# A change to a kernel

A Trainium2 kernel in Tile. Each change is traced through the code before it is run; then its result is given, and at the end why.

## The inputs

From the reference program:

~~~python
D_MODEL = 2048
BATCH = 1
SEQ = 256
DEPTH = 1
HEAD_DIM = 128
NORM_EPS = 1e-6
SB_HEADS = 8
SB_WIDTH = SB_HEADS * HEAD_DIM
SB_BLOCK = 128
CONV_WIDTH = 1024
CONV_KERNEL = 31
SGU_WIDTH = 1024
SGU_GROUPS = 8
SGU_CHUNK = 128
DIL_PATTERNS = ((128, 1), (512, 4), (2048, 16))
DIL_NGROUPS = 3
DIL_SLOTS = 8
DIL_WIDTH = DIL_SLOTS * HEAD_DIM
DIL_BLOCK = 128
N_BRANCH = 4
BRANCH_WIDTH = 1024
IN_SIZES = (SB_WIDTH, SB_WIDTH, SB_WIDTH, SB_WIDTH,
            CONV_WIDTH, CONV_WIDTH, CONV_WIDTH,
            SGU_WIDTH, SGU_WIDTH, SGU_WIDTH,
            DIL_NGROUPS * DIL_WIDTH, DIL_NGROUPS * DIL_WIDTH,
            DIL_WIDTH, DIL_WIDTH)
IN_WIDTH = 18432
kernel_name = "hybrid_sb_conv_sgu_dilated_block"
_first_inputs = setup_inputs
_narrow_inputs = setup_inputs
~~~

The reference program's inputs, by name, type and shape:

~~~text
x: float32 [1, 256, 2048]
norm_g: float32 [1, 2048]
w_in: float32 [1, 2048, 18432]
conv_w: float32 [1, 31, 1024]
conv_b: float32 [1, 1024]
conv_ln_g: float32 [1, 1024]
conv_ln_b: float32 [1, 1024]
sgu_ln_g: float32 [1, 1024]
sgu_ln_b: float32 [1, 1024]
sgu_w: float32 [1, 8, 128, 128]
sgu_b: float32 [1, 8, 128]
w_branch: float32 [1, 4, 1024, 2048]
w_gate: float32 [1, 2048, 8192]
b_gate: float32 [1, 8192]
w_out: float32 [1, 2048, 2048]
final_g: float32 [2048]
~~~

## The kernel

This version passes the check below.

~~~python
from contextlib import ExitStack
import numpy as np
import concourse.bass as bass
import concourse.tile as tile
from concourse import mybir
from concourse._compat import with_exitstack
F32 = mybir.dt.float32
F32R = mybir.dt.float32r
AF = mybir.ActivationFunctionType
ALU = mybir.AluOpType
AX = mybir.AxisListType
P = 128
S = 256
D = 2048
KD = D // P
BW = 1024
KB = BW // P
NH = 8
TAPS = 31
EPS = 1e-6
SCALE = 128 ** -0.5
NEG = -1.0e30
SPLIT_AHEAD = 300
CONV_BEHIND = 100
OFF = dict(a_q=0, a_k=1024, a_v=2048, a_g=3072, b_a=4096, b_b=5120, b_g=6144,
           c_u=7168, c_v=8192, c_g=9216, d_q=10240, d_k=13312, d_v=16384, d_g=17408)
BRANCH = dict(a=0, b=1, c=2, d=3)
def weight_plan():
    plan = []
    def t(name, i):
        plan.append(("in", OFF[name] // P + i))
    def n(name):
        for c in range(2):
            for q in range(4):
                plan.append(("inN", OFF[name] // 512 + c, q))
    def gate(b):
        for i in range(8):
            plan.append(("gate", BRANCH[b] * 16 + 2 * i))
            plan.append(("gate", BRANCH[b] * 16 + 2 * i + 1))
            plan.append(("br", BRANCH[b], i))
    n("d_v")
    for h in range(0, NH, 2):
        t("d_g", h)
        t("d_g", h + 1)
        for hh in (h, h + 1):
            for g in range(3):
                t("d_q", 8 * g + hh)
                t("d_k", 8 * g + hh)
    for i in range(8):
        t("b_a", i)
        t("b_b", i)
    gate("d")
    n("a_v")
    for h in range(0, NH, 2):
        t("a_g", h)
        t("a_g", h + 1)
        for hh in (h, h + 1):
            t("a_q", hh)
            t("a_k", hh)
    for i in range(8):
        t("b_g", i)
    gate("b")
    n("c_v")
    for i in range(8):
        t("c_u", i)
        t("c_g", i)
    gate("a")
    gate("c")
    for c in range(4):
        for q in range(4):
            plan.append(("out", c, q))
    return plan
C_ID, C_TRI, C_ONE, C_NEGM = 0, 128, 256, 384
C_N = 768
V_NG, V_BG, V_CW, V_CB, V_LG, V_LB = 0, 16, 80, 328, 336, 344
V_N = 352
@with_exitstack
def hybrid_block(ctx: ExitStack, tc, w, x, xT, vec, cst, dmask, sgu_wT, sgu_lg, sgu_lb, sgu_b, final_g, out):
    nc = tc.nc
    V, A, T = nc.vector, nc.scalar, nc.tensor
    cp = ctx.enter_context(tc.tile_pool(name="cst", bufs=1))
    big = ctx.enter_context(tc.tile_pool(name="big", bufs=1))
    y_p = ctx.enter_context(tc.tile_pool(name="y", bufs=2))
    t8_p = ctx.enter_context(tc.tile_pool(name="t8", bufs=3))
    st_p = ctx.enter_context(tc.tile_pool(name="st", bufs=3))
    sp_p = ctx.enter_context(tc.tile_pool(name="sp", bufs=5))
    ev_p = ctx.enter_context(tc.tile_pool(name="ev", bufs=2))
    qk_p = ctx.enter_context(tc.tile_pool(name="qk", bufs=6))
    sc_p = ctx.enter_context(tc.tile_pool(name="sc", bufs=3))
    sm_p = ctx.enter_context(tc.tile_pool(name="sm", bufs=4))
    ps_mm = ctx.enter_context(tc.tile_pool(name="psm", bufs=2, space=bass.MemoryType.PSUM))
    ps_2 = ctx.enter_context(tc.tile_pool(name="ps2", bufs=1, space=bass.MemoryType.PSUM))
    ps_s = ctx.enter_context(tc.tile_pool(name="pss", bufs=2, space=bass.MemoryType.PSUM))
    plan = weight_plan()
    pos = [0]
    def load_weights(expect, pieces=1, between=None):
        i = pos[0]
        assert plan[i] == expect, (plan[i], expect)
        pos[0] += 1
        st = st_p.tile([P, 2048], F32, tag="st", name="st")
        n = 2048 // pieces
        for c in range(pieces):
            nc.sync.dma_start(st[:, c * n:(c + 1) * n], w[i][:, c * n:(c + 1) * n])
            if between is not None:
                between(c)
        return st
    def split(hi, lo, src):
        A.activation(hi, src, AF.Copy)
        V.tensor_sub(lo, src, hi.bitcast(F32))
    def next_weights(expect, his=None, los=None):
        st = load_weights(expect)
        res = []
        for c in range(2):
            hi = his[c] if his else sp_p.tile([P, 1024], F32R, tag="hi", name="hi")[:]
            lo = los[c] if los else sp_p.tile([P, 1024], F32R, tag="lo", name="lo")[:]
            with tc.high_priority(SPLIT_AHEAD):
                split(hi, lo, st[:, c * 1024:(c + 1) * 1024])
            res.append((hi, lo))
        return res
    pending = []
    def later(n, fn):
        pending.append([n, fn])
    def tick():
        due = []
        for e in list(pending):
            e[0] -= 1
            if e[0] <= 0:
                pending.remove(e)
                due.append(e[1])
        for fn in due:
            fn()
    def flush():
        while pending:
            tick()
    vec_sb = cp.tile([P, V_N], F32, name="vec_sb")
    nc.scalar.dma_start(vec_sb[:, 0:V_BG], vec[:, 0:V_BG])
    cst_sb = cp.tile([P, C_N], F32, name="cst_sb")
    warm = sm_p.tile([P, 2], F32, tag="rc", bufs=1, name="warm")
    nc.gpsimd.memset(warm[:], 1.0)
    A.activation(warm[:], warm[:], AF.Copy)
    ident = cst_sb[:, C_ID:C_ID + P]
    tri = cst_sb[:, C_TRI:C_TRI + P]
    ones = cst_sb[:, C_ONE:C_ONE + P]
    negm = cst_sb[:, C_NEGM:C_NEGM + 384]
    def rsqrt(dst, src, n, shape):
        w = shape[1]
        sc = ev_p.tile([P, 2, w], F32, tag="bt" if w == S else f"rs{w}", name="rs")
        vp, sq = sc[:, 0, :], sc[:, 1, :]
        V.tensor_scalar(vp, src, 1.0 / n, EPS, op0=ALU.mult, op1=ALU.add)
        A.activation(sq, vp, AF.Sqrt)
        V.reciprocal(dst, sq)
        if shape[1] == 1:
            V.scalar_tensor_tensor(sq, dst, vp, dst, op0=ALU.mult, op1=ALU.mult)
        else:
            V.tensor_mul(sq, dst, dst)
            V.tensor_mul(sq, sq, vp)
        V.tensor_scalar(sq, sq, -0.5, 1.5, op0=ALU.mult, op1=ALU.add)
        V.tensor_mul(dst, dst, sq)
    xt = big.tile([P, KD, S], F32, tag="m16", name="xt")
    xu = [y_p.tile([P, KD, S], F32R, tag="y", name=f"xu{i}") for i in range(2)]
    xhl = big.tile([P, KD, 2 * S], F32R, tag="xhl", name="xhl")
    rstd = sm_p.tile([P, S], F32, tag="mean", bufs=1, name="rstd")
    rstd_n = cp.tile([P, 2], F32, name="rstd_n")
    def load_x(k, n):
        nc.sync.dma_start(xt[:, k:k + n, :], xT[:, k:k + n, :])
    def norm_g(k):
        return vec_sb[:, V_NG + k:V_NG + k + 1]
    def split_x(k):
        A.activation(xu[0][:, k, :], xt[:, k, :], AF.Copy, scale=norm_g(k))
        V.scalar_tensor_tensor(xu[1][:, k, :], xt[:, k, :], norm_g(k), xu[0][:, k, :].bitcast(F32),
                               op0=ALU.mult, op1=ALU.subtract)
    def make_h():
        nc.sync.dma_start(cst_sb[:], cst)
        red = ev_p.tile([P, 2, S], F32, tag="bt", name="red")
        rd2 = ev_p.tile([P, 2, S], F32, tag="bt", name="rd2")
        for q in range(4):
            if q % 2 == 0:
                xsq = t8_p.tile([P, KB, S], F32, tag="t8", name="xsq")
            part = xsq[:, 4 * (q % 2):4 * (q % 2) + 4, :]
            A.activation(part, xt[:, 4 * q:4 * q + 4, :], AF.Square)
            V.tensor_reduce((red if q < 2 else rd2)[:, q % 2, :], part.rearrange("p k t -> p t k"),
                            axis=AX.X, op=ALU.add)
        V.tensor_add(red[:], red[:], rd2[:])
        pp = ps_2.tile([P, 2, 512], F32, tag="a2", name="pp")
        pst, psn = pp[:, 0, :], pp[:, 1, :]
        T.matmul(pst[:, :S], ones, red[:, 0, :], start=True, stop=False)
        T.matmul(pst[:, :S], ones, red[:, 1, :], start=False, stop=True)
        rsqrt(rstd[:], pst[:, :S], float(D), [P, S])
        for q in range(4):
            for k in range(4 * q, 4 * q + 4):
                V.scalar_tensor_tensor(xt[:, k, :], xt[:, k, :], norm_g(k), rstd[:], op0=ALU.mult, op1=ALU.mult)
            ks = slice(4 * q, 4 * q + 4)
            split(xhl[:, ks, 0:S], xhl[:, ks, S:2 * S], xt[:, ks, :])
        for b in range(2):
            T.matmul(psn[:, b:b + 1], rstd[0:1, b * P:(b + 1) * P], ones[0:1, 0:1], start=True, stop=True)
        V.tensor_copy(rstd_n[:], psn[:, 0:2])
    def mm_t(ps, j, weights, rhs, nk):
        for k in range(nk):
            hi, lo = weights[k // 8]
            o = (k % 8) * P
            def full(start, stop):
                T.matmul(ps[:, j, :], hi[:, o:o + P], rhs[:, k, :], start=start, stop=stop)
            def half():
                T.matmul(ps[:, j, 0:S], lo[:, o:o + P], rhs[:, k, 0:S], start=False, stop=False)
            if k < nk - 1:
                full(k == 0, False)
                half()
            else:
                half()
                full(False, True)
    def unit_t(e0, e1):
        ps = ps_mm.tile([P, 2, 512], F32, tag="mm", name="ps")
        mm_t(ps, 0, next_weights(e0), xhl, KD)
        mm_t(ps, 1, next_weights(e1), xhl, KD)
        tick()
        return ps
    def evac(ps, dst):
        bt = ev_p.tile([P, 2, S], F32, tag="bt", name="bt")
        A.activation(bt[:], ps[:, :, S:2 * S], AF.Copy)
        V.tensor_add(dst, ps[:, :, 0:S], bt[:])
    def ft(name, i):
        return ("in", OFF[name] // P + i)
    def proj_t(e0, e1):
        ps = unit_t(e0, e1)
        dst = qk_p.tile([P, 2, S], F32, tag="qk", name="dst")
        evac(ps, dst[:])
        return dst
    def mm_n(ps, weights, k0, lh, first, last, tbs=(0, 1)):
        for kk in range(4):
            hi, lo = weights[kk // 2]
            o = (kk % 2) * 512
            for tb in tbs:
                st = first and kk == 0
                sp = last and kk == 3
                T.matmul(ps[:, tb, :], lh(k0 + kk, 0, tb), hi[:, o:o + 512], start=st, stop=False)
                T.matmul(ps[:, tb, :], lh(k0 + kk, 0, tb), lo[:, o:o + 512], start=False, stop=False)
                T.matmul(ps[:, tb, :], lh(k0 + kk, 1, tb), hi[:, o:o + 512], start=False, stop=sp)
    def x_lh(k, part, tb):
        return xhl[:, k, part * S + tb * P:part * S + (tb + 1) * P]
    def xu_lh(k, part, tb):
        return xu[part][:, k, tb * P:(tb + 1) * P]
    def first_weights(q, expect):
        if q == 0:
            st = load_weights(expect, 4, lambda c: load_x(2 * c, 2) if c < 2 else None)
        elif q == 1:
            st = load_weights(expect, 2, lambda c: load_x(4 + 4 * c, 4))
        else:
            st = load_weights(expect, 1, lambda c: load_x(12, 4) if q == 2 else None)
        n = 512 if q == 0 else 1024
        res = []
        for c in range(2):
            hi = sp_p.tile([P, 1024], F32R, tag="hi", name="hi")[:]
            lo = sp_p.tile([P, 1024], F32R, tag="lo", name="lo")[:]
            for o in range(0, 1024, n):
                for k in range(n // 512):
                    split_x(4 * q + 2 * c + o // 512 + k)
                split(hi[:, o:o + n], lo[:, o:o + n], st[:, c * 1024 + o:c * 1024 + o + n])
            res.append((hi, lo))
        return res
    def proj_n(name, c, step=None, first=False):
        ps = ps_mm.tile([P, 2, 512], F32, tag="mm", name="psn")
        for q in range(4):
            e = ("inN", OFF[name] // 512 + c, q)
            wts = first_weights(q, e) if first and c == 0 else next_weights(e)
            mm_n(ps, wts, 4 * q, xu_lh if first else x_lh, q == 0, q == 3)
            if q % 2:
                tick()
            if step is not None:
                step()
        if first and c == 0:
            make_h()
        return ps
    def proj_v(name, step=None, first=False):
        v = t8_p.tile([P, 2, BW], F32, tag="t8", name="v")
        for c in range(2):
            ps = proj_n(name, c, step=step, first=first)
            for tb in range(2):
                A.activation(v[:, tb, c * 512:(c + 1) * 512], ps[:, tb, :], AF.Copy,
                             scale=rstd_n[:, tb:tb + 1] if first else 1.0)
        return v
    def new_y():
        return y_p.tile([P, KB, 2 * S], F32R, tag="y", name="y")
    def put_y(y, i, n, src):
        A.activation(y[:, i:i + n, 0:S], src, AF.Copy)
        V.tensor_sub(y[:, i:i + n, S:2 * S], src, y[:, i:i + n, 0:S].bitcast(F32))
    def gate_proj(b, y, first=False, sink=None, step=None):
        bi = BRANCH[b]
        for i in range(8):
            gt = proj_t(("gate", bi * 16 + 2 * i), ("gate", bi * 16 + 2 * i + 1))
            for j in range(2):
                c = V_BG + bi * 16 + 2 * i + j
                A.activation(gt[:, j, :], gt[:, j, :], AF.Sigmoid, bias=vec_sb[:, c:c + 1])
            ps = ps_2.tile([P, 2, 512], F32, tag="a2", name="psy")
            wts = next_weights(("br", bi, i))
            for j in range(2):
                mm_t(ps, j, [wts[j]], y, KB)
            tick()
            m = merged[:, 2 * i:2 * i + 2, :]
            yt = qk_p.tile([P, 2, S], F32, tag="qk", name="yt")
            evac(ps, yt[:])
            if first:
                V.tensor_mul(m, yt[:], gt[:])
            else:
                V.tensor_mul(yt[:], yt[:], gt[:])
                if sink is None:
                    V.tensor_add(m, m, yt[:])
                else:
                    V.tensor_add(yt[:], yt[:], m)
                    sink(i, yt)
            if step is not None:
                step()
    vd = proj_v("d_v", first=True)
    nc.gpsimd.dma_start(vec_sb[:, V_BG:], vec[:, V_BG:])
    dm = big.tile([P, KD, S], F32, tag="m16", name="dm")
    dmv = dm[:].rearrange("p a b -> p (a b)")
    nc.gpsimd.dma_start(dmv[:, 0:1152], dmask)
    yd = new_y()
    def d_head(h, sg):
        e0 = sc_p.tile([P, 3, P], F32, tag="e0", bufs=1, name="e0")
        e1 = sc_p.tile([P, 3, S], F32, tag="e1", bufs=1, name="e1")
        sm = sm_p.tile([P, 16], F32, tag="sm", name="sm")
        def scores(g, qk, qs):
            s = ps_s.tile([P, 512], F32, tag="s", name="s")
            T.matmul(s[:, 0:P], qk[:, 0, 0:P], qk[:, 1, 0:P], start=True, stop=True)
            qh, ql, kh, kl = qs[0][:, 0, P:S], qs[1][:, 0, P:S], qs[0][:, 1, :], qs[1][:, 1, :]
            T.matmul(s[:, P:P + S], qh, kh, start=True, stop=False)
            T.matmul(s[:, P:P + S], qh, kl, start=False, stop=False)
            T.matmul(s[:, P:P + S], ql, kh, start=False, stop=True)
            V.tensor_tensor_reduce(e0[:, g, :], s[:, 0:P], dmv[:, g * P:(g + 1) * P], 1.0, -3.0e38,
                                   op0=ALU.add, op1=ALU.max, accum_out=sm[:, g:g + 1])
            V.tensor_tensor_reduce(e1[:, g, :], s[:, P:P + S], dmv[:, 384 + g * S:384 + (g + 1) * S], 1.0, -3.0e38,
                                   op0=ALU.add, op1=ALU.max, accum_out=sm[:, 3 + g:4 + g])
            if g == 2:
                softmax()
        def softmax():
            V.tensor_reduce(sm[:, 6:8], sm[:, 0:6].rearrange("p (b g) -> p b g", b=2), axis=AX.X, op=ALU.max)
            V.tensor_scalar(sm[:, 8:10], sm[:, 6:8], -SCALE, None, op0=ALU.mult)
            for b, e in enumerate((e0, e1)):
                A.activation(e[:], e[:], AF.Exp, bias=sm[:, 8 + b:9 + b], scale=SCALE, accum_out=sm[:, 10 + b:11 + b])
            V.reciprocal(sm[:, 12:14], sm[:, 10:12])
            for b, e in enumerate((e0, e1)):
                V.tensor_add(e[:, 0, :], e[:, 0, :], e[:, 1, :])
                V.tensor_add(e[:, 0, :], e[:, 0, :], e[:, 2, :])
                V.tensor_scalar(e[:, 0, :], e[:, 0, :], sm[:, 12 + b:13 + b], None, op0=ALU.mult)
            later(1, transpose)
        def transpose():
            pT = sc_p.tile([P, 384], F32, tag="pT", bufs=1, name="pT")
            po = ps_2.tile([P, 2, 512], F32, tag="a2", name="po")
            pp, o = po[:, 0, :], po[:, 1, :]
            T.transpose(pp[:, 0:P], e0[:, 0, :], ident)
            T.transpose(pp[:, P:2 * P], e1[:, 0, 0:P], ident)
            T.transpose(pp[:, 2 * P:3 * P], e1[:, 0, P:S], ident)
            A.activation(pT[:], pp[:, 0:384], AF.Copy)
            later(1, lambda: values(pT, o))
        def values(pT, o):
            T.matmul(o[:, 0:S], vd[:, 0, h * P:(h + 1) * P], pT[:, 0:S], start=True, stop=False)
            T.matmul(o[:, P:S], vd[:, 1, h * P:(h + 1) * P], pT[:, S:384], start=False, stop=True)
            V.tensor_mul(sg[:, h % 2, :], o[:, 0:S], sg[:, h % 2, :])
            if h % 2:
                put_y(yd, h - 1, 2, sg[:])
        for g in range(3):
            qk = proj_t(ft("d_q", 8 * g + h), ft("d_k", 8 * g + h))
            qs = [sc_p.tile([P, 2, S], F32R, tag=t, bufs=1, name=t) for t in ("e3", "e4")]
            split(qs[0][:], qs[1][:], qk[:])
            later(1, lambda g=g, qk=qk, qs=qs: scores(g, qk, qs))
    for h0 in range(0, NH, 2):
        sg = proj_t(ft("d_g", h0), ft("d_g", h0 + 1))
        A.activation(sg[:], sg[:], AF.Silu)
        d_head(h0, sg)
        d_head(h0 + 1, sg)
    glu = t8_p.tile([P, KB, S], F32, tag="t8", name="glu")
    cv = t8_p.tile([P, KB, S], F32, tag="t8", name="cv")
    taps = [(i, lag) for i in range(8) for lag in range(TAPS)]
    def conv(n):
        for _ in range(min(n, len(taps))):
            i, lag = taps.pop(0)
            t = V_CW + i * TAPS + TAPS - 1 - lag
            wc = vec_sb[:, t:t + 1]
            dst, src = cv[:, i, lag:S], glu[:, i, 0:S - lag]
            with tc.high_priority(-CONV_BEHIND):
                if lag == 0:
                    V.tensor_scalar(dst, src, wc, vec_sb[:, V_CB + i:V_CB + i + 1], op0=ALU.mult, op1=ALU.add)
                else:
                    V.scalar_tensor_tensor(dst, src, wc, dst, op0=ALU.mult, op1=ALU.add)
    for i in range(8):
        ab = proj_t(ft("b_a", i), ft("b_b", i))
        A.activation(ab[:, 1, :], ab[:, 1, :], AF.Sigmoid)
        V.tensor_mul(glu[:, i, :], ab[:, 0, :], ab[:, 1, :])
        conv(4)
    flush()
    merged = big.tile([P, KD, S], F32, tag="m16", name="merged")
    gate_proj("d", yd, first=True, step=lambda: conv(27))
    def chan_sum(src):
        red = ev_p.tile([P, 2, S], F32, tag="bt", name="red")
        V.tensor_reduce(red[:, 0, :], src.rearrange("p c t -> p t c"), axis=AX.X, op=ALU.add)
        ps = ps_2.tile([P, 2, 512], F32, tag="a2", name="pcs")
        T.matmul(ps[:, 0, 0:S], ones, red[:, 0, :], start=True, stop=True)
        return ps[:, 0, :]
    def bc8(ap):
        return ap.unsqueeze(1).to_broadcast([P, KB, S])
    def conv_norm():
        pm = chan_sum(cv[:])
        mean = sm_p.tile([P, S], F32, tag="mean", bufs=1, name="mean")
        A.activation(mean[:], pm[:, 0:S], AF.Copy, scale=1.0 / BW)
        V.tensor_sub(cv[:], cv[:], bc8(mean[:]))
        csq = t8_p.tile([P, KB, S], F32, tag="t8", name="csq")
        A.activation(csq[:], cv[:], AF.Square)
        pv = chan_sum(csq[:])
        rsqrt(mean[:], pv[:, 0:S], float(BW), [P, S])
        V.tensor_mul(cv[:], cv[:], bc8(mean[:]))
        for i in range(8):
            A.activation(cv[:, i, :], cv[:, i, :], AF.Silu, bias=vec_sb[:, V_LB + i:V_LB + i + 1],
                         scale=vec_sb[:, V_LG + i:V_LG + i + 1])
    one_r = sc_p.tile([P, 2 * P], F32R, tag="e0", bufs=1, name="one_r")
    A.activation(one_r[:], cst_sb[:, C_TRI:C_ONE + P], AF.Copy)
    tri_r, ones_r = one_r[:, 0:P], one_r[:, P:2 * P]
    va = proj_v("a_v", step=None)
    ya = new_y()
    def a_pair(h0):
        sg = proj_t(ft("a_g", h0), ft("a_g", h0 + 1))
        A.activation(sg[:], sg[:], AF.Silu)
        conv(10)
        zm = sc_p.tile([P, 2, 384], F32, tag="e1", bufs=1, name="zm")
        sph = sc_p.tile([P, 2, 384], F32R, tag="e3", bufs=1, name="sph")
        spl = sc_p.tile([P, 2, 384], F32R, tag="e4", bufs=1, name="spl")
        sp = sc_p.tile([P, 2, 384], F32, tag="e2", bufs=1, name="sp")
        def scores(j, qk):
            z = ps_s.tile([P, 512], F32, tag="s", name="z")
            T.matmul(z[:, 0:S], qk[:, 1, 0:P], qk[:, 0, :], start=True, stop=True)
            T.matmul(z[:, S:384], qk[:, 1, P:S], qk[:, 0, P:S], start=True, stop=True)
            V.scalar_tensor_tensor(zm[:, j, :], z[:, 0:384], SCALE, negm, op0=ALU.mult, op1=ALU.add)
            if j:
                A.activation(sp[:], zm[:], AF.Abs)
                A.activation(sp[:], sp[:], AF.Exp, scale=-1.0)
                A.activation(sp[:], sp[:], AF.Ln, bias=1.0)
                V.scalar_tensor_tensor(sp[:], zm[:], 0.0, sp[:], op0=ALU.max, op1=ALU.add)
                split(sph[:], spl[:], sp[:])
                later(1, sums)
        def sums():
            cc = ps_2.tile([P, 2, 512], F32, tag="a2", name="cc")
            for j in range(2):
                c = cc[:, j, :]
                T.matmul(c[:, 0:384], tri_r, sph[:, j, :], start=True, stop=False)
                T.matmul(c[:, P:S], ones_r, sph[:, j, S:384], start=False, stop=False)
                T.matmul(c[:, P:S], ones_r, spl[:, j, S:384], start=False, stop=False)
                T.matmul(c[:, 0:384], tri_r, spl[:, j, :], start=False, stop=True)
                V.tensor_sub(zm[:, j, :], zm[:, j, :], c[:, 0:384])
            A.activation(zm[:], zm[:], AF.Exp)
            later(1, lambda: values(cc[:, 0, :]))
        def values(o):
            for j in range(2):
                h = h0 + j
                T.matmul(o[:, j * S:(j + 1) * S], va[:, 0, h * P:(h + 1) * P], zm[:, j, 0:S],
                         start=True, stop=False)
                T.matmul(o[:, j * S + P:(j + 1) * S], va[:, 1, h * P:(h + 1) * P], zm[:, j, S:384],
                         start=False, stop=True)
            V.tensor_mul(sg[:], o.rearrange("p (j t) -> p j t", j=2), sg[:])
            put_y(ya, h0, 2, sg[:])
        for j in range(2):
            qk = proj_t(ft("a_q", h0 + j), ft("a_k", h0 + j))
            later(1, lambda j=j, qk=qk: scores(j, qk))
            conv(9)
    for h0 in range(0, NH, 2):
        a_pair(h0)
        if h0 == 2:
            conv_norm()
    yb = new_y()
    for i in range(0, 8, 2):
        bg = proj_t(ft("b_g", i), ft("b_g", i + 1))
        A.activation(bg[:], bg[:], AF.Silu)
        V.tensor_mul(bg[:], bg[:], cv[:, i:i + 2, :])
        put_y(yb, i, 2, bg[:])
    flush()
    gate_proj("b", yb)
    swb = t8_p.tile([P, 2, NH, P], F32, tag="t8", name="swb")
    nc.gpsimd.dma_start(swb[:, 0], sgu_wT)
    nc.gpsimd.dma_start(swb[:, 1], sgu_b.unsqueeze(0).to_broadcast([P, NH, P]))
    lgb = t8_p.tile([P, 2, BW], F32, tag="t8", name="lgb")
    nc.gpsimd.dma_start(lgb[:, 0], sgu_lg.to_broadcast([P, BW]))
    nc.gpsimd.dma_start(lgb[:, 1], sgu_lb.to_broadcast([P, BW]))
    nc.gpsimd.affine_select(swb[:, 0], swb[:, 0], pattern=[[0, NH], [1, P]], compare_op=ALU.is_ge, fill=0.0,
                            base=0, channel_multiplier=-1)
    vc = t8_p.tile([P, 2, BW], F32, tag="t8", name="vc")
    for c in range(2):
        ps = proj_n("c_v", c)
        for tb in range(2):
            A.activation(vc[:, tb, c * 512:(c + 1) * 512], ps[:, tb, :], AF.Gelu_apprx_tanh)
    mv = sm_p.tile([P, 2, 2], F32, tag="mv", bufs=1, name="mv")
    bst = sm_p.tile([P, 2, 2, 6], F32, tag="bst", bufs=1, name="bst")
    rc = sm_p.tile([P, 2], F32, tag="rc", bufs=1, name="rc")
    for tb in range(2):
        for c in range(2):
            V.bn_stats(bst[:, tb, c, :], vc[:, tb, c * 512:(c + 1) * 512])
        V.bn_aggr(mv[:, tb, :], bst[:, tb, :, :])
    rsqrt(rc[:], mv[:, :, 1], 1.0, [P, 2])
    for tb in range(2):
        V.tensor_scalar(vc[:, tb, :], vc[:, tb, :], mv[:, tb, 0:1], rc[:, tb:tb + 1],
                        op0=ALU.subtract, op1=ALU.mult)
        V.tensor_mul(vc[:, tb, :], vc[:, tb, :], lgb[:, 0, :])
        V.tensor_add(vc[:, tb, :], vc[:, tb, :], lgb[:, 1, :])
    yc = new_y()
    def c_mix(i, ug):
        pz = ps_s.tile([P, 512], F32, tag="s", name="pz")
        for tb in range(2):
            T.matmul(pz[:, tb * P:(tb + 1) * P], vc[:, tb, i * P:(i + 1) * P], swb[:, 0, i, :], start=True, stop=True)
        zt = ev_p.tile([P, 2, P], F32, tag="bt", name="zt")
        V.tensor_add(zt[:], pz[:, 0:S].rearrange("p (b t) -> p b t", b=2),
                     swb[:, 1, i, :].unsqueeze(1).to_broadcast([P, 2, P]))
        V.tensor_mul(ug[:, 0, :], ug[:, 0, :], zt[:].rearrange("p b t -> p (b t)"))
        V.tensor_mul(ug[:, 0, :], ug[:, 0, :], ug[:, 1, :])
        put_y(yc, i, 1, ug[:, 0:1, :])
    for i in range(8):
        ug = proj_t(ft("c_u", i), ft("c_g", i))
        A.activation(ug[:, 0, :], ug[:, 0, :], AF.Gelu_apprx_tanh)
        A.activation(ug[:, 1, :], ug[:, 1, :], AF.Silu)
        later(2, lambda i=i, ug=ug: c_mix(i, ug))
    gate_proj("a", ya)
    flush()
    mh = y_p.tile([P, KD, S], F32R, tag="y", name="mh")
    ml = [t8_p.tile([P, KB, S], F32R, tag="t8", name=f"ml{i}") for i in range(2)]
    def sink(i, m):
        A.activation(mh[:, 2 * i:2 * i + 2, :], m[:], AF.Copy)
        V.tensor_sub(ml[i // 4][:, 2 * (i % 4):2 * (i % 4) + 2, :], m[:], mh[:, 2 * i:2 * i + 2, :].bitcast(F32))
    gate_proj("c", yc, sink=sink)
    fg = t8_p.tile([P, D], F32, tag="t8", name="fg")
    nc.gpsimd.dma_start(fg[:], final_g.to_broadcast([P, D]))
    r = big.tile([P, 2, D], F32, tag="m16", name="r")
    ss = sm_p.tile([P, 2, 4], F32, tag="ss", bufs=1, name="ss")
    def m_lh(k, part, tb):
        t = mh if part == 0 else ml[k // 8]
        k = k if part == 0 else k % 8
        return t[:, k, tb * P:(tb + 1) * P]
    sq1 = sm_p.tile([P, 2], F32, tag="rc", bufs=1, name="sq1")
    A.activation(sq1[:], ones[:, 0:2], AF.Sqrt)
    wh = big.tile([P, 4, 2, 1024], F32R, tag="xhl", name="wh")
    wl = y_p.tile([P, 2, 2, 1024], F32R, tag="y", name="wl")
    def finish(c, ps, tb):
        cs = slice(c * 512, (c + 1) * 512)
        xr = qk_p.tile([P, 512], F32, tag="qk", name="xr")
        nc.gpsimd.dma_start(xr[:], x[tb * P:(tb + 1) * P, cs])
        V.tensor_add(xr[:], ps[:, tb, :], xr[:])
        sq = ev_p.tile([P, 512], F32, tag="bt", name="sq")
        A.activation(sq[:], xr[:], AF.Square, accum_out=ss[:, tb, c:c + 1])
        V.tensor_mul(r[:, tb, cs], xr[:], fg[:, cs])
    def store(tb):
        sr = sm_p.tile([P, 1], F32, tag="sr", bufs=2, name="sr")
        V.tensor_reduce(sr[:], ss[:, tb, :], axis=AX.X, op=ALU.add)
        rf = sm_p.tile([P, 1], F32, tag="rf", bufs=2, name="rf")
        rsqrt(rf[:], sr[:], float(D), [P, 1])
        for c in range(4):
            cs = slice(c * 512, (c + 1) * 512)
            if c == 3:
                A.activation(r[:, tb, cs], r[:, tb, cs], AF.Copy, scale=rf[:])
            else:
                V.tensor_scalar(r[:, tb, cs], r[:, tb, cs], rf[:], None, op0=ALU.mult)
            (nc.scalar if c % 2 else nc.sync).dma_start(out[tb * P:(tb + 1) * P, cs], r[:, tb, cs])
    for c in range(3):
        ps = ps_mm.tile([P, 2, 512], F32, tag="mm", name="pso")
        for q in range(4):
            mm_n(ps, next_weights(("out", c, q)), 4 * q, m_lh, q == 0, q == 3)
        for tb in range(2):
            finish(c, ps, tb)
    wts = []
    for q in range(4):
        wts.append(next_weights(("out", 3, q), his=[wh[:, q, 0, :], wh[:, q, 1, :]],
                                los=[wl[:, q, 0, :], wl[:, q, 1, :]] if q < 2 else None))
    for tb in range(2):
        ps = ps_mm.tile([P, 2, 512], F32, tag="mm", name="pso")
        for q in range(4):
            mm_n(ps, wts[q], 4 * q, m_lh, q == 0, q == 3, tbs=(tb,))
        finish(3, ps, tb)
        store(tb)
    assert pos[0] == len(plan)
def _layouts(i):
    f = np.float32
    w_in, w_gate, w_br, w_out = (np.asarray(i[n])[0] for n in ("w_in", "w_gate", "w_branch", "w_out"))
    plan = weight_plan()
    w = np.empty((len(plan), P, 2048), f)
    for n, e in enumerate(plan):
        if e[0] in ("in", "gate"):
            m = w_in if e[0] == "in" else w_gate
            w[n] = m[:, e[1] * P:(e[1] + 1) * P].reshape(KD, P, P).transpose(1, 0, 2).reshape(P, 2048)
        elif e[0] == "br":
            m = w_br[e[1]][:, e[2] * 256:(e[2] + 1) * 256]
            w[n] = m.reshape(KB, P, 2, P).transpose(1, 2, 0, 3).reshape(P, 2048)
        else:
            m = w_in if e[0] == "inN" else w_out
            m = m[e[2] * 512:(e[2] + 1) * 512, e[1] * 512:(e[1] + 1) * 512]
            w[n] = m.reshape(4, P, 512).transpose(1, 0, 2).reshape(P, 2048)
    x = np.ascontiguousarray(np.asarray(i["x"])[0])
    xT = np.ascontiguousarray(x.T.reshape(KD, P, S).transpose(1, 0, 2))
    def col(a, n):
        return np.asarray(a).reshape(n, P).T
    vec = np.concatenate([
        col(i["norm_g"], 16), col(i["b_gate"], 64),
        np.asarray(i["conv_w"])[0].reshape(TAPS, KB, P).transpose(2, 1, 0).reshape(P, KB * TAPS),
        col(i["conv_b"], 8), col(i["conv_ln_g"], 8), col(i["conv_ln_b"], 8)], axis=1).astype(f, copy=False)
    r = np.arange(P)
    s, q = r[:, None], np.arange(S)[None, :]
    negm = np.concatenate([np.where(s < q, 0.0, NEG), np.where(s + P < q[:, P:], 0.0, NEG)], axis=1)
    cst = np.concatenate([np.eye(P), r[:, None] >= r[None, :], np.ones((P, P)), negm], axis=1).astype(f)
    dm = []
    for t0, n in ((0, P), (P, S)):
        rel = (r[:, None] + t0) - np.arange(n)[None, :]
        for window, dil in ((128, 1), (512, 4), (2048, 16)):
            dm.append(np.where((rel >= 0) & (rel <= window) & (rel % dil == 0), 0.0, NEG))
    dmask = np.concatenate(dm, axis=1).astype(f)
    return dict(
        w=w, x=x, xT=xT, vec=np.ascontiguousarray(vec), cst=np.ascontiguousarray(cst), dmask=dmask,
        sgu_wT=np.ascontiguousarray(np.asarray(i["sgu_w"])[0].transpose(2, 0, 1)),
        sgu_lg=np.asarray(i["sgu_ln_g"]).reshape(1, BW), sgu_lb=np.asarray(i["sgu_ln_b"]).reshape(1, BW),
        sgu_b=np.asarray(i["sgu_b"])[0], final_g=np.asarray(i["final_g"]).reshape(1, D))
def kernel(**inputs):
    import concourse.bacc as _bacc
    from concourse.bass_utils import run_bass_kernel_spmd as _run
    nc = _bacc.Bacc("TRN2", target_bir_lowering=False, num_devices=1)
    arrays, args = {}, []
    for name, a in _layouts(inputs).items():
        a = np.ascontiguousarray(a)
        arrays[f"in_{name}_dram"] = a
        args.append(nc.dram_tensor(f"in_{name}_dram", a.shape, mybir.dt.from_np(a.dtype), kind="ExternalInput").ap())
    args.append(nc.dram_tensor("out_0_dram", (S, D), F32, kind="ExternalOutput").ap())
    with tile.TileContext(nc, schedule_with_timeline_sim=True) as tc:
        hybrid_block(tc, *args)
    r = _run(nc, [arrays], core_ids=[0])
    return r.results[0]["out_0_dram"].reshape(1, S, D)
~~~

## The check

Each version is built for the chip and then run in the instruction-level simulator with its race detector on. The run must end, and the outputs must be finite and agree with the reference within bounds. A version can fail by a data race, a semaphore race, a deadlock, NaN or inf, wrong values, a read of memory that it has not written, or a refusal by the build. The simulator fills memory that was never written with NaN and refuses most reads of bytes that still belong to an earlier tile. Tile gives a tile its slot at its first write; tiles of one tag take their slots in the order in which the code first writes them, while other ready work may be reordered; a deadlock over slots is found when the kernel is built. The race detector takes semaphore waits and drains, with what follows from them, as order. Queue order serves between TensorE's matmuls and transposes, except in the row-tile case below; on another engine it does not order a compute instruction's write after an earlier compute instruction's read, whatever the distance. It also counts as data races, when nothing orders them, two engines on one PSUM bank and 32-partition quadrant, reads included; two matmuls from different row tiles of one tiling mode into one bank and quadrant; and two Pool instructions in which different Q7 cores both read or both write the same 16 partitions, the cores being counted from each operand's start partition. A wait on an engine's compute instruction covers its earlier compute instructions. Most reads of SBUF or PSUM bytes last written under another tensor's name are refused, padding included.

## Change 1, to the kernel above

~~~diff
--- before.py
+++ after.py
@@ -34,11 +34,15 @@
             for q in range(4):
                 plan.append(("inN", OFF[name] // 512 + c, q))
     def gate(b):
-        for i in range(8):
-            plan.append(("gate", BRANCH[b] * 16 + 2 * i))
-            plan.append(("gate", BRANCH[b] * 16 + 2 * i + 1))
-            plan.append(("br", BRANCH[b], i))
+        for c in range(4):
+            for q in range(4):
+                plan.append(("gateN", BRANCH[b] * 4 + c, q))
+            for q in range(2):
+                plan.append(("brN", BRANCH[b], c, q))
     n("d_v")
+    for i in range(8):
+        t("b_a", i)
+        t("b_b", i)
     for h in range(0, NH, 2):
         t("d_g", h)
         t("d_g", h + 1)
@@ -46,10 +50,10 @@
             for g in range(3):
                 t("d_q", 8 * g + hh)
                 t("d_k", 8 * g + hh)
+    gate("d")
     for i in range(8):
-        t("b_a", i)
-        t("b_b", i)
-    gate("d")
+        t("b_g", i)
+    gate("b")
     n("a_v")
     for h in range(0, NH, 2):
         t("a_g", h)
@@ -57,37 +61,35 @@
         for hh in (h, h + 1):
             t("a_q", hh)
             t("a_k", hh)
-    for i in range(8):
-        t("b_g", i)
-    gate("b")
+    gate("a")
     n("c_v")
     for i in range(8):
         t("c_u", i)
         t("c_g", i)
-    gate("a")
     gate("c")
     for c in range(4):
         for q in range(4):
             plan.append(("out", c, q))
     return plan
-C_ID, C_TRI, C_ONE, C_NEGM = 0, 128, 256, 384
-C_N = 768
-V_NG, V_BG, V_CW, V_CB, V_LG, V_LB = 0, 16, 80, 328, 336, 344
-V_N = 352
+C_ID, C_TRI, C_ONE, C_NEGM, C_SEL = 0, 128, 256, 384, 768
+C_N = 784
+V_NG, V_CW, V_CB, V_LG, V_LB = 0, 16, 264, 272, 280
+V_N = 288
 @with_exitstack
-def hybrid_block(ctx: ExitStack, tc, w, x, xT, vec, cst, dmask, sgu_wT, sgu_lg, sgu_lb, sgu_b, final_g, out):
+def hybrid_block(ctx: ExitStack, tc, w, x, xT, vec, bg, cst, dmask, sgu_wT, sgu_lg, sgu_lb, sgu_b, final_g, out):
     nc = tc.nc
     V, A, T = nc.vector, nc.scalar, nc.tensor
     cp = ctx.enter_context(tc.tile_pool(name="cst", bufs=1))
     big = ctx.enter_context(tc.tile_pool(name="big", bufs=1))
-    y_p = ctx.enter_context(tc.tile_pool(name="y", bufs=2))
-    t8_p = ctx.enter_context(tc.tile_pool(name="t8", bufs=3))
+    y_p = ctx.enter_context(tc.tile_pool(name="y", bufs=1))
+    t8_p = ctx.enter_context(tc.tile_pool(name="t8", bufs=4))
     st_p = ctx.enter_context(tc.tile_pool(name="st", bufs=3))
     sp_p = ctx.enter_context(tc.tile_pool(name="sp", bufs=5))
     ev_p = ctx.enter_context(tc.tile_pool(name="ev", bufs=2))
-    qk_p = ctx.enter_context(tc.tile_pool(name="qk", bufs=6))
+    qk_p = ctx.enter_context(tc.tile_pool(name="qk", bufs=5))
     sc_p = ctx.enter_context(tc.tile_pool(name="sc", bufs=3))
     sm_p = ctx.enter_context(tc.tile_pool(name="sm", bufs=4))
+    gt_p = ctx.enter_context(tc.tile_pool(name="gt", bufs=2))
     ps_mm = ctx.enter_context(tc.tile_pool(name="psm", bufs=2, space=bass.MemoryType.PSUM))
     ps_2 = ctx.enter_context(tc.tile_pool(name="ps2", bufs=1, space=bass.MemoryType.PSUM))
     ps_s = ctx.enter_context(tc.tile_pool(name="pss", bufs=2, space=bass.MemoryType.PSUM))
@@ -133,7 +135,7 @@
         while pending:
             tick()
     vec_sb = cp.tile([P, V_N], F32, name="vec_sb")
-    nc.scalar.dma_start(vec_sb[:, 0:V_BG], vec[:, 0:V_BG])
+    nc.scalar.dma_start(vec_sb[:, 0:V_CW], vec[:, 0:V_CW])
     cst_sb = cp.tile([P, C_N], F32, name="cst_sb")
     warm = sm_p.tile([P, 2], F32, tag="rc", bufs=1, name="warm")
     nc.gpsimd.memset(warm[:], 1.0)
@@ -157,7 +159,8 @@
         V.tensor_scalar(sq, sq, -0.5, 1.5, op0=ALU.mult, op1=ALU.add)
         V.tensor_mul(dst, dst, sq)
     xt = big.tile([P, KD, S], F32, tag="m16", name="xt")
-    xu = [y_p.tile([P, KD, S], F32R, tag="y", name=f"xu{i}") for i in range(2)]
+    xuh = y_p.tile([P, KD, S], F32R, tag="y", name="xuh")
+    xul = [t8_p.tile([P, KB, S], F32R, tag="t8", name=f"xul{i}") for i in range(2)]
     xhl = big.tile([P, KD, 2 * S], F32R, tag="xhl", name="xhl")
     rstd = sm_p.tile([P, S], F32, tag="mean", bufs=1, name="rstd")
     rstd_n = cp.tile([P, 2], F32, name="rstd_n")
@@ -166,17 +169,15 @@
     def norm_g(k):
         return vec_sb[:, V_NG + k:V_NG + k + 1]
     def split_x(k):
-        A.activation(xu[0][:, k, :], xt[:, k, :], AF.Copy, scale=norm_g(k))
-        V.scalar_tensor_tensor(xu[1][:, k, :], xt[:, k, :], norm_g(k), xu[0][:, k, :].bitcast(F32),
+        A.activation(xuh[:, k, :], xt[:, k, :], AF.Copy, scale=norm_g(k))
+        V.scalar_tensor_tensor(xul[k // 8][:, k % 8, :], xt[:, k, :], norm_g(k), xuh[:, k, :].bitcast(F32),
                                op0=ALU.mult, op1=ALU.subtract)
     def make_h():
         nc.sync.dma_start(cst_sb[:], cst)
         red = ev_p.tile([P, 2, S], F32, tag="bt", name="red")
         rd2 = ev_p.tile([P, 2, S], F32, tag="bt", name="rd2")
         for q in range(4):
-            if q % 2 == 0:
-                xsq = t8_p.tile([P, KB, S], F32, tag="t8", name="xsq")
-            part = xsq[:, 4 * (q % 2):4 * (q % 2) + 4, :]
+            part = gt_p.tile([P, 4, S], F32, tag="gt", name="xsq")[:]
             A.activation(part, xt[:, 4 * q:4 * q + 4, :], AF.Square)
             V.tensor_reduce((red if q < 2 else rd2)[:, q % 2, :], part.rearrange("p k t -> p t k"),
                             axis=AX.X, op=ALU.add)
@@ -238,7 +239,8 @@
     def x_lh(k, part, tb):
         return xhl[:, k, part * S + tb * P:part * S + (tb + 1) * P]
     def xu_lh(k, part, tb):
-        return xu[part][:, k, tb * P:(tb + 1) * P]
+        t = xul[k // 8][:, k % 8, :] if part else xuh[:, k, :]
+        return t[:, tb * P:(tb + 1) * P]
     def first_weights(q, expect):
         if q == 0:
             st = load_weights(expect, 4, lambda c: load_x(2 * c, 2) if c < 2 else None)
@@ -283,37 +285,66 @@
     def put_y(y, i, n, src):
         A.activation(y[:, i:i + n, 0:S], src, AF.Copy)
         V.tensor_sub(y[:, i:i + n, S:2 * S], src, y[:, i:i + n, 0:S].bitcast(F32))
+    bgr = cp.tile([P, 512], F32R, name="bgr")
+    sel = cp.tile([P, 16], F32R, name="sel")
+    def gate_bias():
+        b = gt_p.tile([P, 512], F32, tag="gt", name="bg_sb")
+        nc.gpsimd.dma_start(b[:], bg)
+        A.activation(sel[:], cst_sb[:, C_SEL:C_SEL + 16], AF.Copy)
+        A.activation(bgr[:], b[:], AF.Copy)
+        V.tensor_sub(bgr[32:64, :], b[32:64, :], bgr[32:64, :].bitcast(F32))
     def gate_proj(b, y, first=False, sink=None, step=None):
         bi = BRANCH[b]
-        for i in range(8):
-            gt = proj_t(("gate", bi * 16 + 2 * i), ("gate", bi * 16 + 2 * i + 1))
-            for j in range(2):
-                c = V_BG + bi * 16 + 2 * i + j
-                A.activation(gt[:, j, :], gt[:, j, :], AF.Sigmoid, bias=vec_sb[:, c:c + 1])
-            ps = ps_2.tile([P, 2, 512], F32, tag="a2", name="psy")
-            wts = next_weights(("br", bi, i))
-            for j in range(2):
-                mm_t(ps, j, [wts[j]], y, KB)
+        def y_lh(k, part, tb):
+            return y[:, k, part * S + tb * P:part * S + (tb + 1) * P]
+        for c in range(4):
+            g = bi * 4 + c
+            ps = ps_mm.tile([P, 2, 512], F32, tag="mm", name="psg")
+            for tb in range(2):
+                T.matmul(ps[:, tb, :], sel[:, g:g + 1].to_broadcast([P, P]), bgr[:], start=True, stop=False)
+            for q in range(4):
+                mm_n(ps, next_weights(("gateN", g, q)), 4 * q, x_lh, False, q == 3)
+                if q % 2:
+                    tick()
+            gt = gt_p.tile([P, 2, 512], F32, tag="gt", name="gt")
+            A.activation(gt[:], ps[:], AF.Sigmoid)
+            psy = ps_2.tile([P, 2, 512], F32, tag="a2", name="psy")
+            for q in range(2):
+                mm_n(psy, next_weights(("brN", bi, c, q)), 4 * q, y_lh, q == 0, q == 1)
             tick()
-            m = merged[:, 2 * i:2 * i + 2, :]
-            yt = qk_p.tile([P, 2, S], F32, tag="qk", name="yt")
-            evac(ps, yt[:])
+            m = merged[:, :, c * 512:(c + 1) * 512]
             if first:
-                V.tensor_mul(m, yt[:], gt[:])
+                V.tensor_mul(m, psy[:], gt[:])
             else:
-                V.tensor_mul(yt[:], yt[:], gt[:])
-                if sink is None:
-                    V.tensor_add(m, m, yt[:])
-                else:
-                    V.tensor_add(yt[:], yt[:], m)
-                    sink(i, yt)
+                V.tensor_mul(gt[:], psy[:], gt[:])
+                V.tensor_add(m, m, gt[:])
+            if sink is not None:
+                later(1, lambda c=c: sink(c))
             if step is not None:
                 step()
     vd = proj_v("d_v", first=True)
-    nc.gpsimd.dma_start(vec_sb[:, V_BG:], vec[:, V_BG:])
+    nc.gpsimd.dma_start(vec_sb[:, V_CW:], vec[:, V_CW:])
     dm = big.tile([P, KD, S], F32, tag="m16", name="dm")
     dmv = dm[:].rearrange("p a b -> p (a b)")
     nc.gpsimd.dma_start(dmv[:, 0:1152], dmask)
+    glu = t8_p.tile([P, KB, S], F32, tag="t8", name="glu")
+    cv = t8_p.tile([P, KB, S], F32, tag="t8", name="cv")
+    taps = [(i, lag) for i in range(8) for lag in range(TAPS)]
+    def conv(n):
+        for _ in range(min(n, len(taps))):
+            i, lag = taps.pop(0)
+            t = V_CW + i * TAPS + TAPS - 1 - lag
+            wc = vec_sb[:, t:t + 1]
+            dst, src = cv[:, i, lag:S], glu[:, i, 0:S - lag]
+            with tc.high_priority(-CONV_BEHIND):
+                if lag == 0:
+                    V.tensor_scalar(dst, src, wc, vec_sb[:, V_CB + i:V_CB + i + 1], op0=ALU.mult, op1=ALU.add)
+                else:
+                    V.scalar_tensor_tensor(dst, src, wc, dst, op0=ALU.mult, op1=ALU.add)
+    for i in range(8):
+        ab = proj_t(ft("b_a", i), ft("b_b", i))
+        A.activation(ab[:, 1, :], ab[:, 1, :], AF.Sigmoid)
+        V.tensor_mul(glu[:, i, :], ab[:, 0, :], ab[:, 1, :])
     yd = new_y()
     def d_head(h, sg):
         e0 = sc_p.tile([P, 3, P], F32, tag="e0", bufs=1, name="e0")
@@ -360,36 +391,16 @@
                 put_y(yd, h - 1, 2, sg[:])
         for g in range(3):
             qk = proj_t(ft("d_q", 8 * g + h), ft("d_k", 8 * g + h))
+            conv(9)
             qs = [sc_p.tile([P, 2, S], F32R, tag=t, bufs=1, name=t) for t in ("e3", "e4")]
             split(qs[0][:], qs[1][:], qk[:])
             later(1, lambda g=g, qk=qk, qs=qs: scores(g, qk, qs))
     for h0 in range(0, NH, 2):
         sg = proj_t(ft("d_g", h0), ft("d_g", h0 + 1))
         A.activation(sg[:], sg[:], AF.Silu)
+        conv(9)
         d_head(h0, sg)
         d_head(h0 + 1, sg)
-    glu = t8_p.tile([P, KB, S], F32, tag="t8", name="glu")
-    cv = t8_p.tile([P, KB, S], F32, tag="t8", name="cv")
-    taps = [(i, lag) for i in range(8) for lag in range(TAPS)]
-    def conv(n):
-        for _ in range(min(n, len(taps))):
-            i, lag = taps.pop(0)
-            t = V_CW + i * TAPS + TAPS - 1 - lag
-            wc = vec_sb[:, t:t + 1]
-            dst, src = cv[:, i, lag:S], glu[:, i, 0:S - lag]
-            with tc.high_priority(-CONV_BEHIND):
-                if lag == 0:
-                    V.tensor_scalar(dst, src, wc, vec_sb[:, V_CB + i:V_CB + i + 1], op0=ALU.mult, op1=ALU.add)
-                else:
-                    V.scalar_tensor_tensor(dst, src, wc, dst, op0=ALU.mult, op1=ALU.add)
-    for i in range(8):
-        ab = proj_t(ft("b_a", i), ft("b_b", i))
-        A.activation(ab[:, 1, :], ab[:, 1, :], AF.Sigmoid)
-        V.tensor_mul(glu[:, i, :], ab[:, 0, :], ab[:, 1, :])
-        conv(4)
-    flush()
-    merged = big.tile([P, KD, S], F32, tag="m16", name="merged")
-    gate_proj("d", yd, first=True, step=lambda: conv(27))
     def chan_sum(src):
         red = ev_p.tile([P, 2, S], F32, tag="bt", name="red")
         V.tensor_reduce(red[:, 0, :], src.rearrange("p c t -> p t c"), axis=AX.X, op=ALU.add)
@@ -411,6 +422,19 @@
         for i in range(8):
             A.activation(cv[:, i, :], cv[:, i, :], AF.Silu, bias=vec_sb[:, V_LB + i:V_LB + i + 1],
                          scale=vec_sb[:, V_LG + i:V_LG + i + 1])
+    conv_norm()
+    flush()
+    gate_bias()
+    merged = big.tile([P, 2, D], F32, tag="m16", name="merged")
+    gate_proj("d", yd, first=True)
+    yb = new_y()
+    for i in range(0, 8, 2):
+        bg = proj_t(ft("b_g", i), ft("b_g", i + 1))
+        A.activation(bg[:], bg[:], AF.Silu)
+        V.tensor_mul(bg[:], bg[:], cv[:, i:i + 2, :])
+        put_y(yb, i, 2, bg[:])
+    flush()
+    gate_proj("b", yb)
     one_r = sc_p.tile([P, 2 * P], F32R, tag="e0", bufs=1, name="one_r")
     A.activation(one_r[:], cst_sb[:, C_TRI:C_ONE + P], AF.Copy)
     tri_r, ones_r = one_r[:, 0:P], one_r[:, P:2 * P]
@@ -419,7 +443,6 @@
     def a_pair(h0):
         sg = proj_t(ft("a_g", h0), ft("a_g", h0 + 1))
         A.activation(sg[:], sg[:], AF.Silu)
-        conv(10)
         zm = sc_p.tile([P, 2, 384], F32, tag="e1", bufs=1, name="zm")
         sph = sc_p.tile([P, 2, 384], F32R, tag="e3", bufs=1, name="sph")
         spl = sc_p.tile([P, 2, 384], F32R, tag="e4", bufs=1, name="spl")
@@ -459,19 +482,10 @@
         for j in range(2):
             qk = proj_t(ft("a_q", h0 + j), ft("a_k", h0 + j))
             later(1, lambda j=j, qk=qk: scores(j, qk))
-            conv(9)
     for h0 in range(0, NH, 2):
         a_pair(h0)
-        if h0 == 2:
-            conv_norm()
-    yb = new_y()
-    for i in range(0, 8, 2):
-        bg = proj_t(ft("b_g", i), ft("b_g", i + 1))
-        A.activation(bg[:], bg[:], AF.Silu)
-        V.tensor_mul(bg[:], bg[:], cv[:, i:i + 2, :])
-        put_y(yb, i, 2, bg[:])
     flush()
-    gate_proj("b", yb)
+    gate_proj("a", ya)
     swb = t8_p.tile([P, 2, NH, P], F32, tag="t8", name="swb")
     nc.gpsimd.dma_start(swb[:, 0], sgu_wT)
     nc.gpsimd.dma_start(swb[:, 1], sgu_b.unsqueeze(0).to_broadcast([P, NH, P]))
@@ -514,26 +528,29 @@
         A.activation(ug[:, 0, :], ug[:, 0, :], AF.Gelu_apprx_tanh)
         A.activation(ug[:, 1, :], ug[:, 1, :], AF.Silu)
         later(2, lambda i=i, ug=ug: c_mix(i, ug))
-    gate_proj("a", ya)
     flush()
-    mh = y_p.tile([P, KD, S], F32R, tag="y", name="mh")
+    mh = [t8_p.tile([P, KB, S], F32R, tag="t8", name=f"mh{i}") for i in range(2)]
     ml = [t8_p.tile([P, KB, S], F32R, tag="t8", name=f"ml{i}") for i in range(2)]
-    def sink(i, m):
-        A.activation(mh[:, 2 * i:2 * i + 2, :], m[:], AF.Copy)
-        V.tensor_sub(ml[i // 4][:, 2 * (i % 4):2 * (i % 4) + 2, :], m[:], mh[:, 2 * i:2 * i + 2, :].bitcast(F32))
+    def sink(c):
+        pt = ps_mm.tile([P, 4, S], F32, tag="mm", name="pt")
+        for f in range(4):
+            for tb in range(2):
+                o = c * 512 + f * P
+                T.transpose(pt[:, f, tb * P:(tb + 1) * P], merged[:, tb, o:o + P], ident)
+        ks = slice(4 * (c % 2), 4 * (c % 2) + 4)
+        A.activation(mh[c // 2][:, ks, :], pt[:], AF.Copy)
+        V.tensor_sub(ml[c // 2][:, ks, :], pt[:], mh[c // 2][:, ks, :].bitcast(F32))
     gate_proj("c", yc, sink=sink)
-    fg = t8_p.tile([P, D], F32, tag="t8", name="fg")
+    flush()
+    fg = y_p.tile([P, D], F32, tag="y", name="fg")
     nc.gpsimd.dma_start(fg[:], final_g.to_broadcast([P, D]))
     r = big.tile([P, 2, D], F32, tag="m16", name="r")
     ss = sm_p.tile([P, 2, 4], F32, tag="ss", bufs=1, name="ss")
     def m_lh(k, part, tb):
-        t = mh if part == 0 else ml[k // 8]
-        k = k if part == 0 else k % 8
-        return t[:, k, tb * P:(tb + 1) * P]
+        return (ml if part else mh)[k // 8][:, k % 8, tb * P:(tb + 1) * P]
     sq1 = sm_p.tile([P, 2], F32, tag="rc", bufs=1, name="sq1")
     A.activation(sq1[:], ones[:, 0:2], AF.Sqrt)
     wh = big.tile([P, 4, 2, 1024], F32R, tag="xhl", name="wh")
-    wl = y_p.tile([P, 2, 2, 1024], F32R, tag="y", name="wl")
     def finish(c, ps, tb):
         cs = slice(c * 512, (c + 1) * 512)
         xr = qk_p.tile([P, 512], F32, tag="qk", name="xr")
@@ -563,7 +580,7 @@
     wts = []
     for q in range(4):
         wts.append(next_weights(("out", 3, q), his=[wh[:, q, 0, :], wh[:, q, 1, :]],
-                                los=[wl[:, q, 0, :], wl[:, q, 1, :]] if q < 2 else None))
+                                los=[sp_p.tile([P, 1024], F32R, tag="hi", name="wl")[:] for _ in range(2)] if q < 2 else None))
     for tb in range(2):
         ps = ps_mm.tile([P, 2, 512], F32, tag="mm", name="pso")
         for q in range(4):
@@ -577,28 +594,29 @@
     plan = weight_plan()
     w = np.empty((len(plan), P, 2048), f)
     for n, e in enumerate(plan):
-        if e[0] in ("in", "gate"):
-            m = w_in if e[0] == "in" else w_gate
+        if e[0] == "in":
+            m = w_in
             w[n] = m[:, e[1] * P:(e[1] + 1) * P].reshape(KD, P, P).transpose(1, 0, 2).reshape(P, 2048)
-        elif e[0] == "br":
-            m = w_br[e[1]][:, e[2] * 256:(e[2] + 1) * 256]
-            w[n] = m.reshape(KB, P, 2, P).transpose(1, 2, 0, 3).reshape(P, 2048)
         else:
-            m = w_in if e[0] == "inN" else w_out
-            m = m[e[2] * 512:(e[2] + 1) * 512, e[1] * 512:(e[1] + 1) * 512]
+            m = {"inN": w_in, "gateN": w_gate, "out": w_out}[e[0]] if e[0] != "brN" else w_br[e[1]]
+            c, q = e[-2:]
+            m = m[q * 512:(q + 1) * 512, c * 512:(c + 1) * 512]
             w[n] = m.reshape(4, P, 512).transpose(1, 0, 2).reshape(P, 2048)
     x = np.ascontiguousarray(np.asarray(i["x"])[0])
     xT = np.ascontiguousarray(x.T.reshape(KD, P, S).transpose(1, 0, 2))
     def col(a, n):
         return np.asarray(a).reshape(n, P).T
     vec = np.concatenate([
-        col(i["norm_g"], 16), col(i["b_gate"], 64),
+        col(i["norm_g"], 16),
         np.asarray(i["conv_w"])[0].reshape(TAPS, KB, P).transpose(2, 1, 0).reshape(P, KB * TAPS),
         col(i["conv_b"], 8), col(i["conv_ln_g"], 8), col(i["conv_ln_b"], 8)], axis=1).astype(f, copy=False)
     r = np.arange(P)
     s, q = r[:, None], np.arange(S)[None, :]
     negm = np.concatenate([np.where(s < q, 0.0, NEG), np.where(s + P < q[:, P:], 0.0, NEG)], axis=1)
-    cst = np.concatenate([np.eye(P), r[:, None] >= r[None, :], np.ones((P, P)), negm], axis=1).astype(f)
+    sel = (r[:, None] == np.arange(16)) | (r[:, None] == np.arange(16) + 32)
+    cst = np.concatenate([np.eye(P), r[:, None] >= r[None, :], np.ones((P, P)), negm, sel], axis=1).astype(f)
+    bg = np.zeros((P, 512), f)
+    bg[0:16] = bg[32:48] = np.asarray(i["b_gate"])[0].reshape(16, 512)
     dm = []
     for t0, n in ((0, P), (P, S)):
         rel = (r[:, None] + t0) - np.arange(n)[None, :]
@@ -606,7 +624,7 @@
             dm.append(np.where((rel >= 0) & (rel <= window) & (rel % dil == 0), 0.0, NEG))
     dmask = np.concatenate(dm, axis=1).astype(f)
     return dict(
-        w=w, x=x, xT=xT, vec=np.ascontiguousarray(vec), cst=np.ascontiguousarray(cst), dmask=dmask,
+        w=w, x=x, xT=xT, vec=np.ascontiguousarray(vec), bg=bg, cst=np.ascontiguousarray(cst), dmask=dmask,
         sgu_wT=np.ascontiguousarray(np.asarray(i["sgu_w"])[0].transpose(2, 0, 1)),
         sgu_lg=np.asarray(i["sgu_ln_g"]).reshape(1, BW), sgu_lb=np.asarray(i["sgu_ln_b"]).reshape(1, BW),
         sgu_b=np.asarray(i["sgu_b"])[0], final_g=np.asarray(i["final_g"]).reshape(1, D))
~~~

### Trace

1. Hunks in order.
- `weight_plan`: `gate` gives 4 × (4 `gateN` + 2 `brN`). `b_a/b_b` move before the d heads, `b_g` and gate b before `a_v`, gate a before `c_v`.
- Constants: `C_SEL=768`, `C_N=784`, and `vec` shrinks to 288.
- Pools: y 2→1, t8 3→4, qk 6→5, and a new `gt` of 2.
- `xu` becomes `xuh` (y) plus `xul` (two t8). `xsq` moves to `gt`.
- New `bgr`, `sel` and `gate_bias`. `gate_proj` is rewritten with tokens on partitions, in tags mm, a2 and gt.
- conv moves into the d loop, and `conv_norm` comes before the flush.
- `merged` becomes `[P,2,D]`. `mh` moves to t8, and `sink` transposes into an mm tile.
- `fg` moves to y. `wl` moves to tag `hi`.
- Host layouts follow.

2. Space, in bytes per partition: y −16384, t8 +8192, qk −2048, gt 2×4096 = +8192, vec −256, cst +64, `bgr` +2048, `sel` +64. The net is −128, so SBUF shrinks against the passing kernel. In PSUM, `pt [P,4,S]` is 4 KiB, equal to the mm slot, so the 4+2+2 banks stand.

3. Does the plan agree with the calls? d_v, then the pairs `ft("b_a", i), ft("b_b", i)`, d heads, gate d, b_g pairs 0..7, gate b, a_v, a pairs, gate a, c_v, c pairs, gate c, out: the code runs in that order. Each gate chunk consumes `gateN` q=0..3, then `brN` q=0,1. The assert holds at every position.

4. Host data. `c, q = e[-2:]` on `("gateN", bi*4+c, q)` takes columns (bi*4+c)*512, the same 2048 columns per branch as the old `bi*16` blocks of 128. `("brN", b, c, q)` selects `w_br[b]`, rows q*512 of 1024 and columns c*512 of 2048. `vec` is 16+248+8+8+8 = 288, matching 264, 272 and 280. `cst` is 384+384+16 = 784. The dict order `vec, bg, cst` matches the signature. `bg` rows 0..15 and 32..47 hold the bias, and row bi*4+c is chunk c.

5. Name clash: the later `bg = proj_t(...)` rebinds the parameter that the closure `gate_bias` reads. `gate_bias()` is called before that loop, so it still sees the DRAM operand.

6. Bias matmul. `bgr` is written whole by ScalarE, then rows 32..63 become `b - bgr`, with both inputs starting at partition 32. `sel` column g has ones in rows g and g+32. The product is rounded part plus residue, that is, the bias on every token row. Rows never used are zero from the host, so nothing reads unwritten bytes. `to_broadcast([P, P])` gives the stationary operand a free step of 0. Partitions still come from dim 0, and each 4-byte start is element-aligned, which the Trainium skill's SBUF page requires. The Trainium skill states no rule on a zero step there, so a little doubt stays.

7. Accumulation: `start=True` on the bias covers all 512 columns of bank tb. `mm_n(..., False, q == 3)` then adds without start. tb 0 and 1 lie in separate banks, so neither clears the other's written-bits. For `psy`, `q == 0` starts each bank once. The sum is complete before Sigmoid reads it.

8. Operand indices: `x_lh` and `y_lh` give feature × token blocks and weights give feature × 512, so the output is token × feature. `merged[:, :, c*512:...]` has shape [P,2,512], like `psy` and `gt`. Each VectorE product has one PSUM input.

9. t8 first-write order: xul0, xul1, vd, glu, cv, csq, va, swb, lgb, vc, mh0, ml0, mh1, ml1. cv is fifth. Are the xul tiles free by then? Their last reads are in `proj_v("d_v", first=True)`, before the b_a loop. csq takes the other xul slot, and va takes a slot of vd, glu or csq after the flush. At the end mh/ml want all four: va ended before gate a, lgb ended before `c_mix`, and swb and vc ended with the flushed `c_mix`. No cycle forms.

10. y with one slot: xuh is read out before `put_y(yd)`. yd is consumed by gate d before `put_y(yb)`, yb by gate b before ya, ya by gate a before yc, and yc by gate c before the `fg` DMA. Moving gate a ahead of c is what frees it.

11. m16: does the last d score still need `dm` when `merged` is first written? `flush()` precedes gate d, so all scores are issued earlier. `r` follows the flush that runs sink(3).

12. `conv_norm` before the flush: `a2` has one slot, and an open `po` between transpose and values would block `pcs`. For head 6 the ticks in head 7 are: g=0 scores and softmax, g=1 transpose, g=2 values. So only scores(7,2) is pending, and no `po` is open. Taps: 4 × (9 + 6×9) = 252 ≥ 248, so `cv` is complete first. Lag 0 writes each whole row.

13. Sink: sink(0) runs at the next chunk's tick after q=1, with psg1 open. mm holds psg1 and pt0. psg0 was released by Sigmoid already issued. psg2 then needs pt0 or psg1 released, and their readers do not depend on psg2. pt0 waits for the `merged` add, issued before. All slots move on.

14. Transpose indices: feature block k = 4c+f lands in `mh[c // 2][:, 4*(c%2)+f]`, which `m_lh` reads as `[k // 8][:, k % 8]`. ScalarE and VectorE both read `pt`, but `tensor_sub` needs `mh` from the activation, which orders them on the banks.

15. qk with five: in the a pairs, sg_prev, its two qk, sg_new and the next qk make five. sg_prev's last reader is issued in the tick before the sixth is written. In the d loop fewer live at once. In the c loop `later(2)` keeps about three `ug`. No block.

16. `wl`: four `hi` tiles out of five, with none requested afterwards. `lo` holds four for q=2,3. gt: four xsq, the bias tile and one `gt` per chunk, each drained in the chunk, so two slots suffice.

17. No fault found. The riskiest new access is the broadcast `sel` operand; shape, writer and alignment are closed by `A.activation(sel[:], cst_sb[:, C_SEL:C_SEL + 16], AF.Copy)`. The tightest allocation is the single y slot, closed by the order gate a before `c_v`. The forecast is a pass, with a small remainder on a build refusal.

Verdict before the run: it passes the check (chance of passing: 84 in 100).

### Result

The version passed the check. It also gave the right result on a Trainium2 chip.

## Why change 1 passed

A near version deadlocked:

~~~text
DeadlockException: Deadlock detected!
Tile xr_11413 (needed by I-11414, InstDMACopy from kernel.py::562) is waiting for a slot of tag 'qk' of pool 'qk' (bufs=6); all of that tag's slots are held by xr_11022, xr_11028, xr_11171, xr_11177, xr_11320, xr_11326.
Tile mh_9983 (needed by I-10278, InstActivation from kernel.py::543) is waiting for a slot of tag 'y' of pool 'y' (bufs=1); all of that tag's slots are held by y_9182.
Tile psg_10644 (needed by I-10645, InstMatmult from kernel.py::306) is waiting for a slot of tag 'mm' of pool 'psm' (bufs=2); all of that tag's slots are held by pt_10269, pt_10492.
[cut]
~~~

From that version to this one (the hunks that bear on the fault; one other is left out):

~~~diff
--- before.py
+++ after.py
@@ -83,9 +83,9 @@
     big = ctx.enter_context(tc.tile_pool(name="big", bufs=1))
     y_p = ctx.enter_context(tc.tile_pool(name="y", bufs=1))
-    t8_p = ctx.enter_context(tc.tile_pool(name="t8", bufs=3))
+    t8_p = ctx.enter_context(tc.tile_pool(name="t8", bufs=4))
     st_p = ctx.enter_context(tc.tile_pool(name="st", bufs=3))
     sp_p = ctx.enter_context(tc.tile_pool(name="sp", bufs=5))
     ev_p = ctx.enter_context(tc.tile_pool(name="ev", bufs=2))
-    qk_p = ctx.enter_context(tc.tile_pool(name="qk", bufs=6))
+    qk_p = ctx.enter_context(tc.tile_pool(name="qk", bufs=5))
     sc_p = ctx.enter_context(tc.tile_pool(name="sc", bufs=3))
     sm_p = ctx.enter_context(tc.tile_pool(name="sm", bufs=4))
@@ -532,5 +530,5 @@
         later(2, lambda i=i, ug=ug: c_mix(i, ug))
     flush()
-    mh = y_p.tile([P, KD, S], F32R, tag="y", name="mh")
+    mh = [t8_p.tile([P, KB, S], F32R, tag="t8", name=f"mh{i}") for i in range(2)]
     ml = [t8_p.tile([P, KB, S], F32R, tag="t8", name=f"ml{i}") for i in range(2)]
     def sink(c):
@@ -540,18 +538,15 @@
                 o = c * 512 + f * P
                 T.transpose(pt[:, f, tb * P:(tb + 1) * P], merged[:, tb, o:o + P], ident)
-        ks = slice(4 * c, 4 * c + 4)
-        A.activation(mh[:, ks, :], pt[:], AF.Copy)
-        kl = 4 * (c % 2)
-        V.tensor_sub(ml[c // 2][:, kl:kl + 4, :], pt[:], mh[:, ks, :].bitcast(F32))
+        ks = slice(4 * (c % 2), 4 * (c % 2) + 4)
+        A.activation(mh[c // 2][:, ks, :], pt[:], AF.Copy)
+        V.tensor_sub(ml[c // 2][:, ks, :], pt[:], mh[c // 2][:, ks, :].bitcast(F32))
     gate_proj("c", yc, sink=sink)
     flush()
-    fg = t8_p.tile([P, D], F32, tag="t8", name="fg")
+    fg = y_p.tile([P, D], F32, tag="y", name="fg")
     nc.gpsimd.dma_start(fg[:], final_g.to_broadcast([P, D]))
     r = big.tile([P, 2, D], F32, tag="m16", name="r")
     ss = sm_p.tile([P, 2, 4], F32, tag="ss", bufs=1, name="ss")
     def m_lh(k, part, tb):
-        t = mh if part == 0 else ml[k // 8]
-        k = k if part == 0 else k % 8
-        return t[:, k, tb * P:(tb + 1) * P]
+        return (ml if part else mh)[k // 8][:, k % 8, tb * P:(tb + 1) * P]
     sq1 = sm_p.tile([P, 2], F32, tag="rc", bufs=1, name="sq1")
     A.activation(sq1[:], ones[:, 0:2], AF.Sqrt)
~~~

The easiest place to break was `sink`, which runs inside `gate_proj("c", yc, sink=sink)` and there first writes `mh`. `yc` must stay live until chunk 3's `mm_n(psy, ...)`, while tag `y` now has one slot.

The near version took `mh = y_p.tile(...)`. Its message says `mh_9983` waits for tag `y`, held by `y_9182` (by the code, `yc`). Without `mh` the `pt` tiles cannot be drained, so `pt_10269` and `pt_10492` keep both `mm` slots and `psg_10644` (likely chunk 3) gets none. Chunk 3's `psy` matmuls are the last to read `yc`. Their hold behind `psg`, likely through the weight slots, lies in the cut part. The `xr` tiles on `qk` are likely downstream.

This version writes `mh = [t8_p.tile(...) ...]` with `bufs=4`. The four `mh`/`ml` tiles take the slots of `va`, `swb`, `lgb` and `vc`, whose last readers are all issued by the end of the `flush()` that precedes gate c. So `pt` drains without `yc`. `fg` takes `y` only after gate c.

The starting kernel had `bufs=2` on `y`, so `mh` could use the slot of `ya`, finished before it. The rule comes from the message: when all of a tag's slots are held, a first write waits until one of them is released; if every such release needs that write, it gives a deadlock. The chip run also gave the right result.

The trace in hindsight. The forecast was right. Steps 9, 10 and 13 decided it together: the `mh`/`ml` tiles find four finished `t8` slots, `yc` keeps `y` alone until `fg`, and `pt0`'s readers do not depend on `psg2`.

Step 15 is false: "sg_prev, its two qk, sg_new and the next qk make five". The older `qk` tiles are read at the ticks before `qk1` and `sg_new` are written, leaving three live. Its "In the d loop fewer live at once" is also false: `sg_prev`, `sg_new` and the first `qk` again make three. Its "about three `ug`" is one too many: `c_mix(i)` is issued in the tick before the third `ug` is written, so two are live. The conclusion, no block with five slots, stands.

The result settles step 6's doubt: the build and the chip accepted the broadcast `sel` operand.

To carry over. When a pool is cut to one slot, check each tile of that tag first written inside a callback of a loop that still reads the current holder, and whether the callback keeps PSUM slots that the loop's remaining trips need.
